# A change to a kernel

A Trainium2 kernel in raw Bass. Each change is traced through the code before it is run; then its result is given, and at the end why.

## The inputs

From the reference program:

~~~python
D_MODEL = 1024
BATCH = 1
SEQ = 256
DEPTH = 1
GRID_W = 64
CTX_LEN = 256
N_MIXERS = 2
MIXER_GDN = 0
MIXER_POOL = 1
N_DIRS = 2
GDN_HEADS = 8
GDN_HEAD_DIM = 128
GDN_KEY_DIM = GDN_HEADS * GDN_HEAD_DIM
GDN_VALUE_DIM = GDN_HEADS * GDN_HEAD_DIM
GDN_QKV_DIM = 2 * GDN_KEY_DIM + GDN_VALUE_DIM
GDN_AB_DIM = N_DIRS * 2 * GDN_HEADS
GDN_PROJ_DIM = GDN_QKV_DIM + GDN_VALUE_DIM + GDN_AB_DIM
CONV_W = 5
CHUNK = 64
POOL_WINDOWS = (2, 4, 8, 16)
POOL_GROUPS = len(POOL_WINDOWS)
POOL_GROUP_DIM = D_MODEL // POOL_GROUPS
N_EXPERTS = 16
EC_CAPACITY_FACTOR = 2
D_EXPERT = 2048
N_MOD = 6
RMS_EPS = 1e-6
DEPTH_2 = 2
Q_BLOCK = 128
D_RNN = 1024
N_RNN_BLOCKS = 8
RNN_BLOCK = D_RNN // N_RNN_BLOCKS
CONV_WIDTH = 4
LRU_C = 8.0
N_HEADS = 16
HEAD_DIM = 64
D_ATTN = N_HEADS * HEAD_DIM
D_FF = 2816
EPS = 1e-6
N_BRANCH = 2
OFF_LRU_X = 0
OFF_LRU_G = OFF_LRU_X + D_RNN
OFF_Q = OFF_LRU_G + D_RNN
OFF_K = OFF_Q + D_ATTN
OFF_V = OFF_K + D_ATTN
OFF_F = OFF_V + D_ATTN
def setup_inputs(seed=0):
    out = dict(first_inputs(seed))
    for name, value in second_inputs(seed + 1).items():
        if name != "x":
            out[name + "_2"] = value
    return out
def setup_inputs(seed=0):
    import zlib
    import numpy as np
    out = dict(_drawn_inputs(seed))
    spreads = {}
    factors = {'ctx': 4.091,
     'c_ctx': 8.0,
     'b_mod': 2.801,
     'norm_mix_g': 8.0,
     'norm_ffn_g': 8.0,
     'gdn_o_gain': 8.0,
     'g_ffn1_2': 4.462,
     'g_mix_2': 4.825,
     'b_gate_2': 8.0,
     'conv_b_2': 2.822,
     'b_a_2': 26.841,
     'b_x_2': 8.0,
     'g_q_2': 8.0,
     'g_k_2': 8.0,
     'g_ffn2_2': 5.088}
    for name, (base, spread) in spreads.items():
        noise = np.random.default_rng([zlib.crc32(name.encode()), seed]).standard_normal(out[name].shape)
        drawn = base * np.exp(spread * noise) if base else spread * noise
        out[name] = __import__('jax').numpy.asarray(drawn.astype(out[name].dtype))
    for name, factor in factors.items():
        out[name] = (out[name] * factor).astype(out[name].dtype)
    return out
~~~

## The kernel

This version passes the check below. Parts that the changes do not touch are left out, as marked.

~~~python
import math
from contextlib import ExitStack
import concourse.bass as bass
from concourse import mybir
ALU = mybir.AluOpType
ACT = mybir.ActivationFunctionType
F32 = mybir.dt.float32
AX_X = mybir.AxisListType.X
P = 128
D = 1024
KC = D // P
T = 256
# ... lines 13 to 23 left out
LAYERS = 2
FF = 2816
FC = FF // P
AH = 16
HD = 64
# ... lines 29 to 34 left out
C_BD = 6
C_CAUSAL = 7
# ... lines 37 to 44 left out
        self.per = per_turn
        self.sem = {n: ctx.enter_context(nc.semaphore(f"{stage}_{n}")) for n in per_turn}
        self.made = {n: 0 for n in per_turn}
    def next(self, name):
        self.made[name] += 1
        return self.sem[name]
    def value(self, turn, name, count):
        return turn * self.per[name] + count
    def close(self, turns=1):
# ... lines 54 to 57 left out
        self.per = per_turn
        self.sem = {n: ctx.enter_context(nc.semaphore(f"{stage}_{n}")) for n in per_turn}
        self.made = {n: 0 for n in per_turn}
    def next(self, name):
        self.made[name] += 1
        return self.sem[name]
    def at(self, turn, name, count=None):
# ... lines 65 to 68 left out
def first_block_mixer(nc, env, ctx, tiles):
    a = env.inputs
    def sb(name, shape):
        return tiles.enter_context(nc.sbuf_tensor(name, shape, F32))
    const = env.const
    ident = const[:, C_ID, :]
    ones = const[:, C_ONES, :]
    ring = env.ring
    ps = env.ps
# ... lines 78 to 118 left out
    S, W, vs, vn = (space[:, 2048 + 512 * n:2560 + 512 * n].rearrange("p (x c) -> p x c", x=4) for n in range(4))
# ... lines 120 to 165 left out
    env.mix = pr
    env.oT = oT
    env.s_wo = s_wo
    env.s_h1 = s_h1
    env.s_hp = s_hp
    env.mixer_sems = [*rt.sem.values(), *hd.sem.values(), *pr.sem.values(), s_vec, s_x, s_ab, s_mod, *s_w, *s_wo, s_fsw, s_fsr, s_inw, s_xl, s_yl, s_h1, s_hp]
# ... lines 172 to 190 left out
        rows = [("c", 8), ("c_ctx", 8), ("b_mod", 48), ("norm_mix_g", 8), ("norm_ffn_g", 8), ("final_g", 8),
                ("gdn_o_gain", 1)]
        at = 0
# ... lines 194 to 311 left out
                        pe.wait_ge(pre.sem["xn"], 4)
# ... lines 313 to 748 left out
    def vector(dve):
# ... lines 750 to 766 left out
            nc.vector.tensor_scalar(xrow[:, t, :], xrow[:, t, :], stat[:, 0, t:t + 1], None, ALU.mult).then_inc(pre.next("xn"), 1)
# ... lines 768 to 855 left out
        def pair(p):
            hb, par = last_head(p), p % 2
# ... lines 858 to 880 left out
                        nc.vector.tensor_copy(S[:, x, :], ps[4 + x][:, 0:P]).then_inc(pr.next("S"), 1)
                    else:
                        nc.vector.scalar_tensor_tensor(S[:, x, :], S[:, x, :], gtexp[:, 2 * p + hh, d, t:t + 1], ps[4 + x][:, 0:P], ALU.mult, ALU.subtract).then_inc(pr.next("S"), 1)
# ... lines 884 to 973 left out
    def gpsimd(pool):
        nc.gpsimd.memset(cact[:], 0.0).then_inc(pre.next("zeroed"), 1)
        pool.wait_ge(env.slab_free, 2)
        nc.gpsimd.memset(env.wrp, 0.0).then_inc(rt.next("wrp_zero"), 1)
        nc.gpsimd.memset(Y, 0.0)
        nc.gpsimd.memset(X, 0.0).then_inc(pre.next("zeroed"), 1)
        pool.wait_ge(env.slab_free, EARLY_MOD)
        for p in range(PAIRS):
            if p:
                pool.wait_ge(s_inw, 32 * p)
            flat = R.rearrange("p i j -> p (i j)")
            nc.gpsimd.memset(flat, 0.0).then_inc(pr.next("r_zero"), 1)
            pool.wait_ge(s_fsr, 32 * (p + 1))
            pool.wait_ge(pr.sem["r_zero"], pr.at(p, "r_zero"))
            nc.gpsimd.tensor_copy(F[32:64], RT[32:64].rearrange("p i j -> p j i")).then_inc(pr.next("f_low"), 1)
            pool.wait_ge(pr.sem["f_low"], pr.at(p, "f_low", 1))
            nc.gpsimd.memset(flat[:, 0:1024:33], 1.0).then_inc(pr.next("fs"), 1)
            for j in range(31):
                m, n = 31 - j, j + 1
                pool.wait_ge(pr.sem["fs"], pr.at(p, "fs", 2 * j + 1))
                t = outer[:, 0:m * n].rearrange("p (m n) -> p m n", m=m)
                nc.gpsimd.tensor_tensor(t, F[:, j + 1:, j:j + 1].to_broadcast((64, m, n)), R[:, j:j + 1, 0:n].to_broadcast((64, m, n)), ALU.mult).then_inc(pr.next("fs"), 1)
                pool.wait_ge(pr.sem["fs"], pr.at(p, "fs", 2 * j + 2))
                i = nc.gpsimd.tensor_tensor(R[:, j + 1:, 0:n], R[:, j + 1:, 0:n], t, ALU.subtract)
                if j < 30:
                    i.then_inc(pr.next("fs"), 1)
                else:
                    i.then_inc(pr.next("f_low"), 1)
            pool.wait_ge(pr.sem["f_low"], pr.at(p, "f_low"))
            nc.gpsimd.tensor_copy(RT, R.rearrange("p i j -> p j i")).then_inc(pr.next("inverses"), 1)
    def close():
# ... lines 1005 to 1009 left out
GATE_UP_DOWN = (("g", 0), ("u", 0), ("g", 1), ("u", 1), ("g", 2), ("u", 2), ("g", 3), ("u", 3),
# ... lines 1011 to 1014 left out
def expert_slab(env, e, i):
    kind, j = GATE_UP_DOWN[i]
# ... lines 1017 to 1021 left out
def first_block_moe(nc, env, ctx, tiles):
    a = env.inputs
    def sb(name, shape):
        return tiles.enter_context(nc.sbuf_tensor(name, shape, F32))
    const, ring, ps, hT, modT, vec = env.const, env.ring, env.ps, env.hT, env.modT, env.vec
    ident = const[:, C_ID, :]
# ... lines 1028 to 1032 left out
    more = sb("slab_ring_more", [P, NRE - NR, SLAB])
# ... lines 1034 to 1045 left out
    pick = sb("one_hot", [P, NT, EXPERTS, CAP])
# ... lines 1047 to 1060 left out
    env.m_h2 = pre.sem["m_h2"]
    env.lvecs = ex.sem["lvecs"]
    ROW_BANK = (5, 6, 7, 0, 1, 2, 3, 4)
# ... lines 1064 to 1088 left out
    def sync(sp):
        rows = layer_rows()
# ... lines 1091 to 1106 left out
    def tensor(pe):
# ... lines 1108 to 1150 left out
        for e in range(EXPERTS):
            pe.wait_ge(pre.sem["ranks"], 2 * max(e + 1, 2))
            q = e % 4
            one = const[:, C_SLOT, 95 - e // 4:127 - e // 4]
# ... lines 1155 to 1262 left out
    def vector(dve):
        def link(ins):
            ins.then_inc(pre.next("m_self"), 1)
            dve.wait_ge(pre.sem["m_self"], pre.made["m_self"])
# ... lines 1267 to 1287 left out
        for e in range(EXPERTS):
# ... lines 1289 to 1292 left out
            row = ps[ROW_BANK[e // 2]][:, (e % 2) * T:(e % 2 + 1) * T]
# ... lines 1294 to 1344 left out
        env.weighted = weighted
    def gpsimd(pool):
        nc.gpsimd.memset(env.rows[:], 0.0).then_inc(pre.next("rows_zero"), 1)
        pool.wait_ge(pre.sem["beat_ps"], EXPERTS)
        nc.gpsimd.memset(hid[:, 0:P], 0.0).then_inc(pre.next("zeroed"), 1)
    def close():
# ... lines 1351 to 1379 left out
V_FFN, V_MIX, V_BG, V_CW, V_CB, V_BA, V_BX, V_LAM, V_GQ, V_GK, V_BF, NVL = (0, 96), 8, 16, 32, 64, 72, 80, 88, 104, 105, 106, 107
def layer_slab(env, layer, i):
    name, how, at, n = LAYER_PLAN[i]
# ... lines 1383 to 1394 left out
def second_block(nc, env, out, ctx):
    def sb(name, shape):
        return ctx.enter_context(nc.sbuf_tensor(name, shape, F32))
    const, ring, ps, hT, vec = env.const, env.ring, env.ps, env.hT, env.vec
    ident = const[:, C_ID, :]
# ... lines 1400 to 1406 left out
    qn = sb("qnT", [P, KC, T])
    kn = sb("knT", [P, KC, T])
# ... lines 1409 to 1414 left out
    ug = gl
    sqn = r
    sqb = r[:].rearrange("p (b n) t -> p b (n t)", n=2)
    oT = qn
    rnb = sb("rnorms", [P, 512])
# ... lines 1420 to 1435 stand in the diff
        "yl_ps": 1, "ml": 2, "m": 8})
    spare = [ring[:, slot, :] for slot in (0, 5, 1)]
    assert set((0, 5, 1)).isdisjoint(range(FIRST_SLOT, FIRST_SLOT + NRD))
    wsum = [[spare[par][:, 1024 * i:1024 * (i + 1)].rearrange("p (k n) -> p k n", k=4) for i in range(4)] for par in range(2)]
    wsum_down = [[spare[par][:, 1024 * i:1024 * (i + 1)].rearrange("p (k n) -> p k n", k=2) for i in range(4)] for par in range(2)]
    xsum = [spare[2][:, 512 * i:512 * (i + 1)].rearrange("p (k n) -> p k n", k=4) for i in range(4)]
    hsum = [[spare[2][:, 2048 + 1024 * par + 256 * i:2048 + 1024 * par + 256 * (i + 1)].rearrange("p (k n) -> p k n", k=2) for i in range(4)] for par in range(2)]
    down_kept = [xr[:, 2 * i:2 * i + 2, :].rearrange("p a (b t) -> p (a b) t", b=2) for i in range(4)]
    DOWN_AT = [sum(DOWN[:d]) for d in range(len(DOWN))]
# ... lines 1445 to 1450 stand in the diff
    J_11, J_22, J_12 = range(1, 4)
# ... lines 1452 to 1478 left out
    W_P1, W_P5, W_P6, W_P2, W_P7, W_P3 = range(1, 7)
    K_P1, K_P5, K_U2 = range(1, 4)
    J_21 = 4
    tail_x = (gl, oT, oT, xr, xr)
    tail_xsum = [([kn[:].rearrange("p k (h t) -> p (k h) t", h=2)[:, 4 * i:4 * i + 4, :] for i in range(4)], [r[:].rearrange("p k (h t) -> p (k h) t", h=2)[:, 4 * i:4 * i + 4, :] for i in range(4)], xsum)[set_] for set_ in (0, 1, 1, 2, 2)]
    tail_set = (0, 1, 1, 2, 2)
    tail_kept = [[spare[2][:, 2048 + 1024 * par + 256 * i:2048 + 1024 * par + 256 * (i + 1)].rearrange("p (j t) -> p j t", j=2) for i in range(3)] for par in range(2)]
    V_BANKS = ((0, 1, 7), (2, 3, 7))
    QK_BANKS = ((2, 3, 7), (0, 1, 6), (2, 3, 7))
    QK_PAR = (1, 0, 1)
    def qk_up_at(q, event):
        return 61 + 6 * q + event
    def qk_joined_at(q, event):
        return 30 + 4 * q + event
# ... lines 1493 to 1496 left out
    def qk_quarter(q, i, t):
        tile = kn if q else qn
# ... lines 1499 to 1550 left out
    def tensor(pe):
        for l in range(LAYERS):
# ... lines 1553 to 1568 left out
                        pe.wait_ge(ly.sem["nred"], ly.value(l, "nred", 2 * n + 2))
# ... lines 1570 to 1578 left out
                    pe.wait_ge(ly.sem["ug"], ly.value(l, "ug", 8 * n + k + 1))
# ... lines 1580 to 1585 left out
                pe.wait_ge(ly.sem["xn"], ly.value(l, "xn", 8 * n + 8))
# ... lines 1587 to 1598 left out
            def ffn(n):
# ... lines 1600 to 1612 left out
                        pe.wait_ge(ly.sem["gate_sc"], ly.value(l, "gate_sc", 2 * n + 2))
                    elif s > 2:
                        pe.wait_ge(ly.sem["joined"], ly.value(l, "joined", joined_at(n, s - 2, J_12)))
# ... lines 1616 to 1634 left out
                    pe.wait_ge(ly.sem["joined"], ly.value(l, "joined", joined_at(n, s, J_22)))
                    used(product(X, w[:, 4:8, 256:512], T4))
                pe.wait_ge(ly.sem["hid"], ly.value(l, "hid", hid_at(n, UP - 2)))
                for d, nk in enumerate(DOWN):
# ... lines 1639 to 1645 left out
                    for m in LAST_ORDER if last else (2, 1, 5, 6, 7, 3, 4):
# ... lines 1647 to 1656 left out
                                                     start=(d == 0 and j == 0 and k == 0), stop=(last and k == kh - 1), skip_group_check=True)
                        if last and m != LAST_ORDER[-1]:
# ... lines 1659 to 1669 stand in the diff
                T1, T2, T3, T4 = xsum
                X, Y, Z = (ps[b][:, 0:T] for b in QK_BANKS[q])
# ... lines 1672 to 1677 left out
                def summed(event):
                    pe.wait_ge(ly.sem["wsums"], ly.value(l, "wsums", qk_wsum_at(q, event)))
                    if q == 0:
                        pe.wait_ge(ly.sem["xsums"], ly.value(l, "xsums", v_xsum_at(event)))
                def copied(event):
                    pe.wait_ge(ly.sem["up_copy"], ly.value(l, "up_copy", qk_copied_at(q, event)))
                if q == 1:
                    pe.wait_ge(ly.sem["q_sc"], ly.value(l, "q_sc", 2))
                elif q == 2:
                    pe.wait_ge(ly.sem["joined"], ly.value(l, "joined", qk_joined_at(0, J_21)))
# ... lines 1688 to 1699 stand in the diff
                summed(4)
                copied(K_P5)
                product(Y, S4, uT[:, 4:8, P:]).then_inc(ly.next("up_ps"), 1)
                pe.wait_ge(ly.sem["joined"], ly.value(l, "joined", qk_joined_at(q, J_22)))
                used(product(X, w[:, 4:8, 256:512], T4))
            first_slab(1, "qk_ps")
            for q in range(3):
                qk_slab(q)
            pe.wait_ge(ly.sem["joined"], ly.value(l, "joined", qk_joined_at(1, J_11)))
            w = take()
            for k in range(KC):
                i = nc.tensor.matmul(ps[6][0:AH, 0:T], w[:, k * AH:(k + 1) * AH], uT[:, k, :], start=(k == 0), stop=(k == KC - 1))
            used(i)
            for s in range(2):
# ... lines 1714 to 1723 left out
                    pe.wait_ge(ly.sem["xsums"], ly.value(l, "xsums", v_xsum_at(event)))
# ... lines 1725 to 1737 stand in the diff
                pe.wait_ge(ly.sem["joined"], ly.value(l, "joined", v_joined_at(0, J_11) if s else qk_joined_at(2, J_11)))
# ... lines 1739 to 1745 left out
                pe.wait_ge(ly.sem["joined"], ly.value(l, "joined", v_joined_at(s, J_22)))
                used(product(X, T4, w[:, 4:8, 256:512]))
            def scores(p):
                if p:
                    pe.wait_ge(ly.sem["s_masked"], ly.value(l, "s_masked", p))
# ... lines 1751 to 1763 stand in the diff
                    pe.wait_ge(ly.sem["p_norm"], ly.value(l, "p_norm", p + 1))
                pe.wait_ge(ly.sem["pT"], ly.value(l, "pT", 2 * p + hh)) if p + hh else pe.wait_ge(ly.sem["cumt"], ly.value(l, "cumt", 1))
                for n in range(3):
                    i = nc.tensor.transpose(ps[6][:, n * P:(n + 1) * P], Sx[:, p % 2, hh, n * P:(n + 1) * P], ident)
                i.then_inc(ly.next("pT_ps"), 1)
            def heads_out(p):
# ... lines 1770 to 1772 left out
                for t in range(NT):
                    for hh in range(2):
                        h, r0 = 2 * p + hh, hh * HD
# ... lines 1776 to 1778 left out
            def last_pair_beside(x, before):
                w = take()
                for j in range(4):
# ... lines 1782 to 1785 left out
                    elif j == 2:
                        probs_transposed(7, 1)
                    elif j == 3:
# ... lines 1789 to 1792 left out
                    if j == 1:
                        i.then_inc(ly.next("yl_ps"), 1)
                used(i)
            pe.wait_ge(ly.sem["cum"], ly.value(l, "cum", 1))
            pe.wait_ge(ly.sem["qk_norm"], ly.value(l, "qk_norm", 8))
            for t in range(NT):
                i = nc.tensor.matmul(ps[6][:, t * AH:(t + 1) * AH], fg[0:AH, 1, t * P:(t + 1) * P], ident[0:AH, 0:AH], start=(t == 0), stop=True,
                                     skip_group_check=True)
            i.then_inc(ly.next("cumT_ps"), 1)
            def mix_slab(u):
# ... lines 1803 to 1818 left out
                    pe.wait_ge(ly.sem["joined"], ly.value(l, "joined", mix_joined_at(uu, event)))
                if u == 0:
                    pe.wait_ge(ly.sem["v_out"], ly.value(l, "v_out", 1))
                    pe.wait_ge(ly.sem["joined"], ly.value(l, "joined", v_joined_at(0, J_12)))
                elif u == 1:
                    pe.wait_ge(ly.sem["joined"], ly.value(l, "joined", v_joined_at(1, J_12)))
# ... lines 1825 to 1841 left out
                    pe.wait_ge(ly.sem["v_out"], ly.value(l, "v_out", 2))
# ... lines 1843 to 1865 left out
                            pe.wait_ge(ly.sem["joined"], ly.value(l, "joined", mix_joined_at(2, J_12 if b < 2 else J_21)))
# ... lines 1867 to 1878 left out
                pe.wait_ge(ly.sem["joined"], ly.value(l, "joined", mix_joined_at(7 if b else 6, J_12 if b else J_21)))
# ... lines 1880 to 1911 left out
                pe.wait_ge(ly.sem["joined"], ly.value(l, "joined", tail_joined_at(v, J_22)))
                used(product(X, w[:, 4:8, 256:512], T4))
            pe.wait_ge(ly.sem["joined"], ly.value(l, "joined", mix_joined_at(7, J_21)))
            pe.wait_ge(ly.sem["s_masked"], ly.value(l, "s_masked", 8))
# ... lines 1916 to 1920 left out
            pe.wait_ge(ly.sem["joined"], ly.value(l, "joined", tail_joined_at(0, J_21)))
            tail_slab(2)
            pe.wait_ge(ly.sem["joined"], ly.value(l, "joined", tail_joined_at(1, J_21)))
            pe.wait_ge(ly.sem["m"], ly.value(l, "m", 4))
            tail_slab(3)
            pe.wait_ge(ly.sem["joined"], ly.value(l, "joined", tail_joined_at(2, J_21)))
# ... lines 1927 to 1937 left out
    S_QK, S_F, S_V, S_LX, S_LG0, S_WA, S_WX, S_LG1, S_G, S_LO, S_AO, S_WO = 17, 21, 22, 24, 26, 27, 28, 29, 30, 34, 36, 38
    def bank_of_run(l, name, b, first_slab, before=0):
# ... lines 1940 to 1942 left out
    def through(l, i):
        return l * LAYER_SLABS + SLABS_BEFORE + i + 1
    def two(ap):
        return ap.rearrange("p (k t) -> p k t", k=2)
    def scalar(act):
        act.wait_ge(env.lvecs, 1)
        for l in range(LAYERS):
            vl = vall[:, l, :]
# ... lines 1951 to 1957 left out
                        act.wait_ge(ly.sem["nsq"], k // 2 + 1)
                        nc.scalar.activation(rnx[:, 0:2], sqn[:, k, 0:2], ACT.Copy).then_inc(ly.next("nred"), 1)
                        act.wait_ge(ly.sem["nred"], k // 4 + 1)
                act.wait_ge(ly.sem["nsum_ps"], 1)
# ... lines 1962 to 1964 left out
            def norm(n):
                for c in range(4):
                    act.wait_ge(ly.sem["res"], ly.value(l, "res", 4 * (n - 1) + c + 1))
                    if n == 2:
                        dst, src = sqn[:, 2 * c:2 * c + 2, :], hT[:, 2 * c:2 * c + 2, :]
                    else:
                        i, t = QUARTERS[c]
                        dst, src = sqn[:, 4 * i:4 * i + 4, t * P:(t + 1) * P], quarter_of_h(i, t)
                    nc.scalar.activation(dst, src, ACT.Square).then_inc(ly.next("nsq"), 1)
                act.wait_ge(ly.sem["nsum_ps"], ly.value(l, "nsum_ps", n + 1))
                nc.scalar.activation(rnb[:, 0:T], ps[(3, 3, 7)[n]][:, 0:T], ACT.Sqrt, bias=env.eps[:, 0:1], scale=1.0 / D).then_inc(ly.next("nroot"), 1)
            def ffn(n):
                for b in range(2):
                    act.wait_ge(ly.sem["gate_sc"], ly.value(l, "gate_sc", 2 * n + b + 1))
                    nc.scalar.activation(hid[:, 2 * b:2 * b + 2, :], hid[:, 2 * b:2 * b + 2, :], ACT.Silu).then_inc(ly.next("gate_act"), 1)
                for s in range(1, UP):
# ... lines 1981 to 1984 left out
                    def gate_joined(i, t, event):
                        gate, dst = quarter(s, i, t)
                        if gate:
                            act.wait_ge(ly.sem["joined"], ly.value(l, "joined", joined_at(n, s, event)))
                            nc.scalar.activation(dst, dst, ACT.Silu).then_inc(ly.next("gate_act"), 1)
# ... lines 1990 to 1996 left out
                    gate, dst = quarter(s, 1, 0)
                    if gate:
                        act.wait_ge(env.slab_free, through(l, S_UP[n] + s))
                        nc.scalar.activation(dst, X, ACT.Silu).then_inc(ly.next("gate_act"), 1)
                act.wait_ge(ly.sem["down_ps"], ly.value(l, "down_ps", 6 * n + 1))
# ... lines 2002 to 2006 left out
            act.wait_ge(ly.sem["lam_x"], ly.value(l, "lam_x", 1))
# ... lines 2008 to 2024 stand in the diff
                made, bank = ((W_P1, 0), (W_P6, 0), (W_P5, 1))[which]
                act.wait_ge(ly.sem["up_ps"], ly.value(l, "up_ps", qk_up_at(q, made)))
                nc.scalar.activation(tail_kept[QK_PAR[q]][which], two(ps[QK_BANKS[q][bank]][:, 0:T]), ACT.Copy).then_inc(ly.next("up_copy"), 1)
            qk_squares(0)
            qk_squares(1)
# ... lines 2030 to 2038 stand in the diff
                dst = tail_kept[s % 2][which]
                made, bank = ((W_P1, 0), (W_P6, 0), (W_P5, 1))[which]
                act.wait_ge(ly.sem["up_ps"], ly.value(l, "up_ps", v_up_at(s, made)))
                nc.scalar.activation(dst.rearrange("p j t -> p (j t)"), ps[V_BANKS[s][bank]][:, 0:T], ACT.Copy).then_inc(ly.next("up_copy"), 1)
# ... lines 2043 to 2052 stand in the diff
                src = fg[0:AH, 0, :] if n == 0 else fg[0:AH, 1, :]
                nc.scalar.activation(fg[0:AH, 1, :], src, f, scale=s, bias=b).then_inc(ly.next("f_act"), 1)
                act.wait_ge(ly.sem["f_act"], ly.value(l, "f_act", n + 1))
# ... lines 2056 to 2065 stand in the diff
                i.then_inc(ly.next("s_exp"), 1)
            def probs_out(p, hh):
# ... lines 2068 to 2072 left out
            def lx_out(b):
                act.wait_ge(ly.sem["joined"], ly.value(l, "joined", mix_joined_at(b // 2, (J_12, J_21)[b % 2])))
                for j in range(2):
                    n = 2 * b + j
                    i = nc.scalar.activation(xr[:, n, :], r[:, n, :], ACT.Identity,
                                             scale=vl[:, V_CW + 24 + n:V_CW + 25 + n], bias=vl[:, V_CB + n:V_CB + n + 1])
                i.then_inc(ly.next("xr0"), 1)
            def lg_out(b):
                act.wait_ge(ly.sem["joined"], ly.value(l, "joined", mix_joined_at(2 + b // 2, (J_12, J_21)[b % 2])))
                nc.scalar.activation(gl[:, 2 * b:2 * b + 2, :], gl[:, 2 * b:2 * b + 2, :], ACT.Gelu_apprx_tanh).then_inc(ly.next("lgelu"), 1)
            def rx_out(which):
                dst, bias, name, dn, s = ((r, V_BA, "ra_ps", "r", S_WA), (ig, V_BX, "ix_ps", "i", S_WX))[which]
# ... lines 2085 to 2096 left out
                    act.wait_ge(ly.sem["joined"], ly.value(l, "joined", mix_joined_at(4 + v, (J_12, J_21)[half])))
# ... lines 2098 to 2156 left out
    def vector(dve):
        for l in range(LAYERS):
            vl = vall[:, l, :]
            def link(ins):
                ins.then_inc(ly.next("l_self"), 1)
                dve.wait_ge(ly.sem["l_self"], ly.made["l_self"])
            def first_gained(k):
                dve.wait_ge(env.m_h2, k + 1)
                nc.vector.tensor_scalar(ug[:, k, :], hT[:, k, :], env.gain0[:, 1, k:k + 1], None, ALU.mult).then_inc(ly.next("ug"), 1)
# ... lines 2166 to 2169 left out
                    nc.vector.tensor_scalar(ug[:, k, :], hT[:, k, :], gain[:, k:k + 1], None, ALU.mult).then_inc(ly.next("ug"), 1)
# ... lines 2171 to 2182 left out
                        dve.wait_ge(ly.sem["nsq"], ly.value(l, "nsq", 4 * n + (2 if n == 2 else 3) * (1 - half) + 4 * half))
                        i = nc.vector.tensor_tensor(sqn[:, 4 * half:4 * half + 2, :], sqn[:, 4 * half:4 * half + 2, :], sqn[:, 4 * half + 2:4 * half + 4, :], ALU.add)
                    i.then_inc(ly.next("nred"), 1)
                    dve.wait_ge(ly.sem["nred"], ly.value(l, "nred", 2 * n + 1))
                    nc.vector.tensor_tensor(sqn[:, 0:2, :], sqn[:, 0:2, :], sqn[:, 4:6, :], ALU.add).then_inc(ly.next("nred"), 1)
# ... lines 2188 to 2193 left out
                dve.wait_ge(ly.sem["nroot"], ly.value(l, "nroot", n + 1))
                link(nc.vector.reciprocal(rnb[:, 0:T], rnb[:, 0:T]))
                for k in range(KC):
                    nc.vector.tensor_tensor(uT[:, k, :], ug[:, k, :], rnb[:, 0:T], ALU.mult).then_inc(ly.next("xn"), 1)
# ... lines 2198 to 2200 left out
                    dve.wait_ge(ly.sem["xn"], ly.value(l, "xn", 16))
# ... lines 2202 to 2220 left out
                dve.wait_ge(ly.sem["xn"], ly.value(l, "xn", 16 * n + 8))
# ... lines 2222 to 2259 left out
            def ffn(n):
                for b in range(2):
                    dve.wait_ge(*bank_of_run(l, "up_ps", b, S_UP[n], 169 * n))
                    nc.vector.tensor_tensor(hid[:, 2 * b:2 * b + 2, :], two(ps[b][:, :]), rn2, ALU.mult).then_inc(ly.next("gate_sc"), 1)
                for s in range(1, UP):
                    X, Y, Z = (two(ps[3 * (s % 2) + i][:, 0:T]) for i in range(3))
                    p1, u2, p5 = kept[s % 2]
                    def joined(i, t, event, produced, copied, src, own):
                        gate, dst = quarter(s, i, t)
                        dve.wait_ge(ly.sem["up_ps"], ly.value(l, "up_ps", up_at(n, s, produced)))
                        dve.wait_ge(ly.sem["up_copy"], ly.value(l, "up_copy", copied_at(n, s, copied)))
                        nc.vector.tensor_tensor(dst if gate else own, src, own, ALU.add).then_inc(ly.next("joined"), 1)
# ... lines 2272 to 2282 left out
                    gate, dst = quarter(s, 1, 0)
# ... lines 2284 to 2355 left out
            for b in range(2):
                dve.wait_ge(*bank_of_run(l, "qk_ps", b, S_QK))
                nc.vector.tensor_tensor(qn[:, 2 * b:2 * b + 2, :], two(ps[b][:, :]), rn2, ALU.mult).then_inc(ly.next("q_sc"), 1)
            def v_wsums(s, first):
# ... lines 2360 to 2363 left out
                if first:
                    dve.wait_ge(env.full[layer_slot(i)], full_at(l, i))
                    dve.wait_ge(env.slab_free, through(l, S_QK + 2 + s))
# ... lines 2367 to 2373 left out
            def v_joined(s, i, t, made, copied, bank, own):
                dve.wait_ge(ly.sem["up_ps"], ly.value(l, "up_ps", v_up_at(s, made)))
                dve.wait_ge(ly.sem["up_copy"], ly.value(l, "up_copy", v_copied_at(s, copied)))
                nc.vector.tensor_tensor(v_quarter(s, i, t), ps[V_BANKS[s][bank]][:, 0:T], tail_kept[s % 2][own].rearrange("p j t -> p (j t)"), ALU.add).then_inc(ly.next("joined"), 1)
# ... lines 2378 to 2389 stand in the diff
                    dve.wait_ge(env.slab_free, through(l, S_QK + 1 + q))
                    ins = nc.vector.tensor_copy(qk_quarter(q, i, t), src)
                else:
                    dve.wait_ge(ly.sem["up_ps"], ly.value(l, "up_ps", qk_up_at(q, made)))
                    dve.wait_ge(ly.sem["up_copy"], ly.value(l, "up_copy", qk_copied_at(q, copied)))
                    ins = nc.vector.tensor_tensor(qk_quarter(q, i, t), src, tail_kept[QK_PAR[q]][own], ALU.add)
                ins.then_inc(ly.next("joined"), 1)
            for q in range(3):
                if q < 2:
# ... lines 2399 to 2418 stand in the diff
            v_wsums(1, False)
# ... lines 2420 to 2428 stand in the diff
                A11, A21, A12, A22 = (w[:, 4 * h:4 * h + 4, f * 256:(f + 1) * 256] for h in range(2) for f in range(2))
                S1, S2, S3, S4 = wsum[u % 2]
                if first:
                    dve.wait_ge(env.full[layer_slot(i)], full_at(l, i))
                    dve.wait_ge(env.slab_free, through(l, MIX_SLAB[u - 2] if u >= 2 else S_V + u))
# ... lines 2434 to 2440 left out
            def mix_joined(u, i, t, made, copied, bank, own):
                src = two(ps[MIX_BANKS[u % 2][bank]][:, 0:T])
                if own is None:
                    dve.wait_ge(env.slab_free, through(l, MIX_SLAB[u]))
                    ins = nc.vector.tensor_copy(mix_quarter(u, i, t), src)
                else:
                    dve.wait_ge(ly.sem["up_ps"], ly.value(l, "up_ps", mix_up_at(u, made)))
                    dve.wait_ge(ly.sem["up_copy"], ly.value(l, "up_copy", mix_copied_at(u, copied)))
                    ins = nc.vector.tensor_tensor(mix_quarter(u, i, t), src, tail_kept[u % 2][own], ALU.add)
# ... lines 2450 to 2455 left out
            def taps(b):
                dve.wait_ge(ly.sem["xr0"], ly.value(l, "xr0", b + 1))
                for j in range(3):
                    o = 3 - j
                    for m in range(2):
                        n = 2 * b + m
                        i = nc.vector.scalar_tensor_tensor(xr[:, n, o:T], r[:, n, 0:T - o], vl[:, V_CW + 8 * j + n:V_CW + 8 * j + n + 1], xr[:, n, o:T], ALU.mult, ALU.add)
                    if j < 2:
                        link(i)
                    else:
                        i.then_inc(ly.next("xr"), 1)
            def masked(p):
                dve.wait_ge(ly.sem["s_ps"], ly.value(l, "s_ps", p + 1))
# ... lines 2469 to 2478 stand in the diff
                link(nc.vector.reduce_max(m[:, 0, 1, :], sx[:, :, P:384], AX_X))
                nc.vector.tensor_scalar(m[:, 1], m[:, 0], -1.0, None, ALU.mult).then_inc(ly.next("s_max"), 1)
            def normed(p):
                sx, m = Sx[:, p % 2], mx[:, p % 2]
                dve.wait_ge(ly.sem["s_exp"], ly.value(l, "s_exp", p + 1))
                link(nc.vector.reciprocal(m[:, 2], m[:, 2]))
                nc.vector.tensor_tensor(sx[:, :, 0:P], sx[:, :, 0:P], m[:, 2, 0, :].unsqueeze(2).to_broadcast((P, 2, P)), ALU.mult)
                nc.vector.tensor_tensor(sx[:, :, P:384], sx[:, :, P:384], m[:, 2, 1, :].unsqueeze(2).to_broadcast((P, 2, 2 * P)), ALU.mult).then_inc(ly.next("p_norm"), 1)
# ... lines 2487 to 2497 left out
            dve.wait_ge(ly.sem["cumT_ps"], ly.value(l, "cumT_ps", 1))
# ... lines 2499 to 2552 left out
            def tail_joined(v, i, t, event, made, copied, src, own):
# ... lines 2554 to 2563 left out
                if v >= 3:
                    ins = nc.vector.tensor_tensor(hT[:, c:c + 2, cols], own, hT[:, c:c + 2, cols], ALU.add)
                    if event >= J_12:
                        ins.then_inc(ly.next("res"), 1)
                elif v == 0:
                    ins = nc.vector.tensor_tensor(gates[:, c:c + 2, cols], own, gates[:, c:c + 2, cols], ALU.mult)
                    if event == J_21:
                        ins.then_inc(ly.next("joined"), 1)
                else:
                    g = gates[:, 8 + c:10 + c, cols]
                    ins = nc.vector.tensor_tensor(g, own, g, ALU.mult)
# ... lines 2575 to 2607 left out
            for b in range(2):
                dve.wait_ge(*bank_of_run(l, "yl_ps", b, S_LO))
                nc.vector.tensor_tensor(gates[:, 2 * b:2 * b + 2, :], gates[:, 2 * b:2 * b + 2, :], two(ps[b][:, :]), ALU.mult).then_inc(ly.next("ml"), 1)
# ... lines 2611 to 2623 left out
            norm(2)
            ffn(1)
# ... lines 2626 to 2634 stand in the diff
    env = Env()
    env.inputs = inputs
    with ExitStack() as ctx:
        env.ctx = ctx
        def sb(name, shape):
            return ctx.enter_context(nc.sbuf_tensor(name, shape, F32))
        env.const = sb("const_masks", [P, N_SHARED, P])
# ... lines 2642 to 2657 left out
        env.slab_free = env.ctx.enter_context(nc.semaphore("slab_free"))
# ... lines 2659 to 2668 left out
        dense, dense_close = second_block(nc, env, out, ctx)
        with nc.Block() as block:
# ... lines 2671 to 2681 left out
            def _(act):
                mixer[2](act)
                moe[2](act)
                dense[2](act)
            @block.vector
            def _(dve):
                mixer[3](dve)
                moe[3](dve)
                dense[3](dve)
            @block.gpsimd
# ... lines 2692 to 2697 stand in the diff
def constants():
    import numpy as np
# ... lines 2700 to 2726 left out
def kernel(**inputs):
# ... lines 2728 to 2733 left out
    for name in _INS:
        arrays[f"in_{name}"] = _np.ascontiguousarray(inputs[name])
        aps[name] = nc.dram_tensor(f"in_{name}", arrays[f"in_{name}"].shape, _mybir.dt.float32, kind="ExternalInput").ap()
    arrays["in_masks"] = constants()
    aps["const"] = nc.dram_tensor("in_masks", arrays["in_masks"].shape, _mybir.dt.float32, kind="ExternalInput").ap()
# ... lines 2739 to 2742 left out
~~~

## The check

Each version is built for the chip and then run in the instruction-level simulator with its race detector on. The run must end, and the outputs must be finite and agree with the reference within bounds. A version can fail by a data race, a semaphore race, a deadlock, NaN or inf, wrong values, a read of memory that it has not written, or a refusal by the build. The simulator fills memory that was never written with NaN and refuses most reads of bytes that still belong to an earlier tile.

## Change 1, to the kernel above

~~~diff
--- before.py
+++ after.py
@@ -1420,16 +1420,17 @@
     rnx = sb("first_rnorm", [P, T])
     pT = (sb("probsT", [P, 384])[:], env.router[:])
     fg = sb("forget", [64 + AH, 3, T])
+    frow_dram = nc.dram_tensor("forget_rows", (LAYERS, AH, T), F32, kind="Internal").ap()
     cumt = sb("cum_tokens", [P, NT, AH])
     mx = sb("attn_stats", [P, 2, 3, NT, 2])
     xrow = r[:].rearrange("p k t -> p (k t)")
     s_out = env.s_out
     pre = Signals(nc, ctx, "out", {"first_sum_ps": 0, "first_root": 0, "first_self": 0, "first_x": 0, "outT_ps": 0, "out_rows": 0, "out_rows_a": 0})
     ly = Signals(nc, ctx, "layer", {
-        "l_self": 86, "lam_x": 1, "ug": 24, "gate_sc": 4, "down_ps": 12, "q_sc": 2, "nsq": 12, "nsum_ps": 3, "nred": 6, "nroot": 3, "xn": 24,
+        "l_self": 78, "lam_x": 1, "ug": 24, "gate_sc": 4, "down_ps": 12, "q_sc": 2, "nsq": 12, "nsum_ps": 3, "nred": 6, "nroot": 3, "xn": 24,
         "up_ps": 230, "gate_act": 40, "hid": 44, "xsums": 72, "wsums": 200, "up_copy": 116, "joined": 128, "res": 12,
-        "qk_ps": 1, "qk_sq": 8, "qk_sum_ps": 8, "qk_root": 8, "qk_norm": 8, "v_out": 2,
-        "f_in": 1, "f_act": 3, "cum": 1, "cumT_ps": 1, "cumt": 1,
+        "qk_ps": 1, "qk_sq": 8, "qk_rec": 4, "qk_spread": 4, "pick": 4, "qk_sum_ps": 4, "qk_root": 4, "qk_norm": 8, "v_out": 2,
+        "f_in": 1, "f_act": 3, "cum": 1, "f_mask": 16, "cumT_ps": 1, "cumt": 1,
         "xr0": 4, "xr": 4, "ra_ps": 3, "r": 4, "ix_ps": 3, "i": 4, "lgelu": 4, "gate": 8,
         "lam": 1, "ix": 4, "lru_act": 4, "lru": 4,
         "s_ps": 8, "s_masked": 8, "s_max": 8, "s_exp": 8, "p_norm": 8, "pT_ps": 16, "pT": 16, "o_ps": 8, "o_out": 8,
@@ -1445,6 +1446,11 @@
     BANK = {1: 0, 6: 1, 2: 3, 5: 4, 3: 5, 4: 6, 7: 7}
     LAST_ORDER = (1, 6, 7, 2, 5, 3, 4)
     QUARTERS = ((0, 0), (1, 1), (0, 1), (1, 0))
+    frow = [rnb[:].rearrange("p (h t) -> p h t", h=2), spare[2][:, 2048:4096].rearrange("p (h n) -> p h n", h=2)[:, :, 768:1024]]
+    pick = rnb[:, T:T + P]
+    fdiag = rnx[:].rearrange("p (h t) -> p h t", h=2)
+    s_frow_out = ctx.enter_context(nc.semaphore("forget_rows_stored"))
+    s_frow = [ctx.enter_context(nc.semaphore(f"forget_rows_loaded{par}")) for par in range(2)]
     kept = [[gl[:, 4 * par + i, :].rearrange("p (j t) -> p j t", j=2) for i in range(3)] for par in range(2)]
     UP = 2 * FF // 512
     E_P1, E_P2, E_P6, E_P5, E_P7, E_P3 = range(1, 7)
@@ -1659,11 +1665,22 @@
                             i.then_inc(ly.next("down_ps"), 1)
                     used(i)
             ffn(0)
-            def qk_sums(b):
-                pe.wait_ge(ly.sem["qk_sq"], ly.value(l, "qk_sq", b + 1))
-                if b >= 2:
-                    pe.wait_ge(ly.sem["qk_root"], ly.value(l, "qk_root", b - 1))
-                nc.tensor.matmul(ps[4 + b % 2][:, :], const[:, C_BD, :], sqb[:, b % 2, :], start=True, stop=True).then_inc(ly.next("qk_sum_ps"), 1)
+            def qk_sums(q):
+                pe.wait_ge(ly.sem["qk_sq"], ly.value(l, "qk_sq", 2 * q + 2))
+                if q:
+                    pe.wait_ge(ly.sem["qk_norm"], ly.value(l, "qk_norm", 2 * q))
+                for g in range(4):
+                    i = nc.tensor.matmul(ps[4][32 * g:32 * g + 32, 0:T], const[:, C_BD, 48:80], sqb[:, g // 2, (g % 2) * T:(g % 2 + 1) * T],
+                                         start=True, stop=True, skip_group_check=True)
+                i.then_inc(ly.next("qk_sum_ps"), 1)
+            def qk_spread(q):
+                if q == 0:
+                    pe.wait_ge(ly.sem["pick"], ly.value(l, "pick", 4))
+                pe.wait_ge(ly.sem["qk_rec"], ly.value(l, "qk_rec", q + 1))
+                for g in range(4):
+                    i = nc.tensor.matmul(ps[5 - g // 2][:, (g % 2) * T:(g % 2 + 1) * T], pick[32 * g:32 * g + 32, :], rnb[32 * g:32 * g + 32, 0:T],
+                                         start=(g % 2 == 0), stop=True, skip_group_check=True)
+                i.then_inc(ly.next("qk_spread"), 1)
             def qk_slab(q):
                 w = take().rearrange("p (k n) -> p k n", k=KC)
                 S1, S2, S3, S4 = wsum[QK_PAR[q]]
@@ -1688,12 +1705,12 @@
                 product(X, w[:, 0:4, 0:256], uT[:, 0:4, 0:P], start=True).then_inc(ly.next("up_ps"), 1)
                 summed(1)
                 product(Y, S1, T1, start=True).then_inc(ly.next("up_ps"), 1)
-                qk_sums(2 * q)
+                qk_sums(q)
                 summed(2)
                 copied(K_P1)
                 product(X, S2, T2).then_inc(ly.next("up_ps"), 1)
                 product(Z, w[:, 4:8, 0:256], uT[:, 4:8, 0:P], start=True).then_inc(ly.next("up_ps"), 1)
-                qk_sums(2 * q + 1)
+                qk_spread(q)
                 summed(3)
                 copied(K_U2)
                 product(X, S3, T3).then_inc(ly.next("up_ps"), 1)
@@ -1725,13 +1742,13 @@
                 def copied(event):
                     pe.wait_ge(ly.sem["up_copy"], ly.value(l, "up_copy", v_copied_at(s, event)))
                 if s == 0:
-                    qk_sums(6)
+                    qk_sums(3)
                 pe.wait_ge(ly.sem["joined"], ly.value(l, "joined", qk_joined_at(1 + s, J_21)))
                 product(X, uT[:, 0:4, 0:P], w[:, 0:4, 0:256], start=True).then_inc(ly.next("up_ps"), 1)
-                if s == 0:
-                    qk_sums(7)
                 summed(1)
                 product(Y, T1, S1, start=True).then_inc(ly.next("up_ps"), 1)
+                if s == 0:
+                    qk_spread(3)
                 summed(2)
                 copied(K_P1)
                 product(X, T2, S2).then_inc(ly.next("up_ps"), 1)
@@ -1751,13 +1768,8 @@
                 for lo, hi, q0 in ((0, P, 0), (P, 384, P)):
                     for hh in range(2):
                         r0 = hh * HD
-                        nc.tensor.matmul(ps[4 + hh][:, lo:hi], qn[r0:r0 + HD, p, q0:q0 + P], kn[r0:r0 + HD, p, 0:hi - lo],
-                                         start=(lo == 0), stop=False, skip_group_check=True)
-                for lo, hi in ((0, P), (P, 384)):
-                    for hh in range(2):
-                        r0 = hh * HD
-                        row = ident[r0:r0 + AH, r0 + 2 * p + hh:r0 + 2 * p + hh + 1].to_broadcast((AH, P))
-                        i = nc.tensor.matmul(ps[4 + hh][:, lo:hi], row, fg[r0:r0 + AH, 2, 0:hi - lo], start=False, stop=True, skip_group_check=True)
+                        i = nc.tensor.matmul(ps[4 + hh][:, lo:hi], qn[r0:r0 + HD, p, q0:q0 + P], kn[r0:r0 + HD, p, 0:hi - lo],
+                                             start=(lo == 0), stop=True, skip_group_check=True)
                 i.then_inc(ly.next("s_ps"), 1)
             def probs_transposed(p, hh):
                 if hh == 0:
@@ -2008,17 +2020,15 @@
             nc.scalar.activation(lam[:, 2, :], lam[:, 1, :], ACT.Exp).then_inc(ly.next("lru_act"), 1)
             ffn(0)
             norm(1)
-            def qk_root(b):
-                act.wait_ge(ly.sem["qk_sum_ps"], ly.value(l, "qk_sum_ps", b + 1))
-                if b >= 1:
-                    act.wait_ge(ly.sem["qk_norm"], ly.value(l, "qk_norm", b))
-                nc.scalar.activation(rnb[:], ps[4 + b % 2][:, :], ACT.Sqrt, bias=env.eps[:, 0:1], scale=1.0 / HD).then_inc(ly.next("qk_root"), 1)
+            def qk_root(q):
+                act.wait_ge(ly.sem["qk_sum_ps"], ly.value(l, "qk_sum_ps", q + 1))
+                nc.scalar.activation(rnb[:, 0:T], ps[4][:, 0:T], ACT.Sqrt, bias=env.eps[:, 0:1], scale=1.0 / HD).then_inc(ly.next("qk_root"), 1)
             def qk_squares(b):
                 if b < 2:
                     act.wait_ge(ly.sem["q_sc"], ly.value(l, "q_sc", b + 1))
                 else:
                     act.wait_ge(ly.sem["joined"], ly.value(l, "joined", qk_joined_at(b // 2 - 1, (J_12, J_21)[b % 2])))
-                    act.wait_ge(ly.sem["qk_sum_ps"], ly.value(l, "qk_sum_ps", b - 1))
+                    act.wait_ge(ly.sem["qk_sum_ps"], ly.value(l, "qk_sum_ps", b // 2))
                 x = (qn if b < 4 else kn)[:, 2 * (b % 4):2 * (b % 4) + 2, :].rearrange("p k t -> p (k t)")
                 nc.scalar.activation(sqb[:, b % 2, :], x, ACT.Square).then_inc(ly.next("qk_sq"), 1)
             def qk_copied(q, which):
@@ -2030,9 +2040,8 @@
             for q in range(3):
                 qk_copied(q, 0)
                 qk_copied(q, 2)
-                qk_root(2 * q)
+                qk_root(q)
                 qk_copied(q, 1)
-                qk_root(2 * q + 1)
                 qk_squares(2 * q + 2)
                 qk_squares(2 * q + 3)
             def v_copied(s, which):
@@ -2043,10 +2052,9 @@
             def v_last(s):
                 act.wait_ge(env.slab_free, through(l, S_V + s))
                 nc.scalar.activation(v_quarter(s, 1, 0), ps[V_BANKS[s][0]][:, 0:T], ACT.Copy).then_inc(ly.next("v_out"), 1)
-            qk_root(6)
+            qk_root(3)
             v_copied(0, 0)
             v_copied(0, 2)
-            qk_root(7)
             v_copied(0, 1)
             act.wait_ge(ly.sem["f_in"], ly.value(l, "f_in", 1))
             for n, (f, s, b) in enumerate(((ACT.Abs, 1.0, 0.0), (ACT.Exp, -1.0, 0.0), (ACT.Ln, 1.0, 1.0))):
@@ -2056,10 +2064,21 @@
             v_last(0)
             v_copied(1, 0)
             v_copied(1, 2)
+            act.wait_ge(ly.sem["cum"], ly.value(l, "cum", 1))
+            nc.scalar.dma_start(frow_dram[l], fg[0:AH, 2, :]).then_inc(s_frow_out, 16)
             v_copied(1, 1)
+            def rows_in(p):
+                rows = frow_dram[l:l + 1, 2 * p:2 * p + 2, :].rearrange("o h t -> o (h t)").to_broadcast((P, 2 * T))
+                nc.scalar.dma_start(frow[p % 2], rows.rearrange("p (h t) -> p h t", h=2)).then_inc(s_frow[p % 2], 16)
+            act.wait_ge(s_frow_out, 16 * (l + 1))
+            act.wait_ge(ly.sem["qk_norm"], ly.value(l, "qk_norm", 8))
+            rows_in(0)
+            rows_in(1)
             v_last(1)
             def exps(p):
                 act.wait_ge(ly.sem["s_max"], ly.value(l, "s_max", p + 1))
+                if p + 2 < AH // 2:
+                    rows_in(p + 2)
                 for hh in range(2):
                     for t, (lo, hi) in enumerate(((0, P), (P, 384))):
                         i = nc.scalar.activation(Sx[:, p % 2, hh, lo:hi], Sx[:, p % 2, hh, lo:hi], ACT.Exp, bias=mx[:, p % 2, 1, t, hh:hh + 1], accum_out=mx[:, p % 2, 2, t, hh:hh + 1])
@@ -2378,12 +2397,14 @@
             def gates_in():
                 dve.wait_ge(env.slab_free, through(l, S_F))
                 nc.vector.tensor_scalar(fg[0:AH, 0, :], ps[6][0:AH, 0:T], vl[0:AH, V_BF:V_BF + 1], None, ALU.add).then_inc(ly.next("f_in"), 1)
+            def qk_reciprocal(q):
+                dve.wait_ge(ly.sem["qk_root"], ly.value(l, "qk_root", q + 1))
+                nc.vector.reciprocal(rnb[:, 0:T], rnb[:, 0:T]).then_inc(ly.next("qk_rec"), 1)
             def qk_normed(b):
-                dve.wait_ge(ly.sem["qk_root"], ly.value(l, "qk_root", b + 1))
-                link(nc.vector.reciprocal(rnb[:], rnb[:]))
+                dve.wait_ge(ly.sem["qk_spread"], ly.value(l, "qk_spread", b // 2 + 1))
                 dst, g = (qn, V_GQ) if b < 4 else (kn, V_GK)
                 x = dst[:, 2 * (b % 4):2 * (b % 4) + 2, :]
-                nc.vector.scalar_tensor_tensor(x, x, vl[:, g:g + 1], two(rnb[:]), ALU.mult, ALU.mult).then_inc(ly.next("qk_norm"), 1)
+                nc.vector.scalar_tensor_tensor(x, x, vl[:, g:g + 1], two(ps[5 - b % 2][:, :]), ALU.mult, ALU.mult).then_inc(ly.next("qk_norm"), 1)
             def qk_joined(q, i, t, made, copied, bank, own):
                 src = two(ps[QK_BANKS[q][bank]][:, 0:T])
                 if own is None:
@@ -2399,20 +2420,22 @@
                     qk_wsums(q + 1, True)
                 else:
                     v_wsums(0, True)
-                qk_normed(2 * q)
-                qk_normed(2 * q + 1)
+                qk_reciprocal(q)
                 qk_joined(q, 0, 0, W_P2, K_P1, 2, 0)
                 if q < 2:
                     qk_wsums(q + 1, False)
                 else:
                     v_wsums(0, False)
+                qk_normed(2 * q)
                 qk_joined(q, 1, 1, W_P7, K_P5, 0, 2)
+                qk_normed(2 * q + 1)
                 qk_joined(q, 0, 1, W_P3, K_U2, 1, 1)
                 qk_joined(q, 1, 0, None, None, 0, None)
             gates_in()
+            qk_reciprocal(3)
             qk_normed(6)
+            v_joined(0, 0, 0, W_P2, K_P1, 2, 0)
             qk_normed(7)
-            v_joined(0, 0, 0, W_P2, K_P1, 2, 0)
             v_joined(0, 1, 1, W_P7, K_P5, 0, 2)
             v_joined(0, 0, 1, W_P3, K_U2, 1, 1)
             v_wsums(1, True)
@@ -2420,9 +2443,7 @@
             dve.wait_ge(ly.sem["f_act"], ly.value(l, "f_act", 3))
             link(nc.vector.scalar_tensor_tensor(fg[0:AH, 0, :], fg[0:AH, 0, :], 0.0, fg[0:AH, 1, :], ALU.min, ALU.subtract))
             link(nc.vector.tensor_tensor_scan(fg[0:AH, 1, :], const[0:AH, C_ONES2:C_ONES2 + 2, :].rearrange("p a b -> p (a b)"), fg[0:AH, 0, :], 0.0, ALU.mult, ALU.add))
-            for r0 in (0, HD):
-                i = nc.vector.tensor_scalar(fg[r0:r0 + AH, 2, :], fg[0:AH, 1, :], -1.0, None, ALU.mult)
-            i.then_inc(ly.next("cum"), 1)
+            nc.vector.tensor_scalar(fg[0:AH, 2, :], fg[0:AH, 1, :], -1.0, None, ALU.mult).then_inc(ly.next("cum"), 1)
             def mix_wsums(u, first):
                 i = MIX_SLAB[u]
                 w = ring[:, layer_slot(i), :].rearrange("p (k n) -> p k n", k=KC)
@@ -2469,10 +2490,11 @@
                 if p >= 2:
                     dve.wait_ge(ly.sem["pT_ps"], ly.value(l, "pT_ps", 2 * (p - 1)))
                 sx, m = Sx[:, p % 2], mx[:, p % 2]
+                dve.wait_ge(ly.sem["f_mask"], ly.value(l, "f_mask", 2 * p + 2))
                 for hh in range(2):
                     h = 2 * p + hh
-                    nc.vector.scalar_tensor_tensor(sx[:, hh, 0:P], ps[4 + hh][:, 0:P], cumt[:, 0, h:h + 1], const[:, C_CAUSAL + 1, :], ALU.add, ALU.add)
-                    i = nc.vector.scalar_tensor_tensor(sx[:, hh, P:384], ps[4 + hh][:, P:384], cumt[:, 1, h:h + 1], const[:, C_CAUSAL:C_CAUSAL + 2, :].rearrange("p a b -> p (a b)"), ALU.add, ALU.add)
+                    nc.vector.scalar_tensor_tensor(sx[:, hh, 0:P], ps[4 + hh][:, 0:P], cumt[:, 0, h:h + 1], fdiag[:, hh, :], ALU.add, ALU.add)
+                    i = nc.vector.scalar_tensor_tensor(sx[:, hh, P:384], ps[4 + hh][:, P:384], cumt[:, 1, h:h + 1], frow[p % 2][:, hh, :], ALU.add, ALU.add)
                 i.then_inc(ly.next("s_masked"), 1)
                 dve.wait_ge(ly.sem["s_masked"], ly.value(l, "s_masked", p + 1))
                 nc.vector.reduce_max(m[:, 0, 0, :], sx[:, :, 0:P], AX_X)
@@ -2626,9 +2648,26 @@
         for half in range(2):
             dve.wait_ge(pre.sem["outT_ps"], half + 1)
             nc.vector.tensor_copy(xrow[:, half * 512:(half + 1) * 512], ps[half][:, :]).then_inc(pre.next("out_rows"), 1)
+    def gpsimd(pool):
+        for l in range(LAYERS):
+            pool.wait_ge(env.slab_free, through(0, 0)) if l == 0 else pool.wait_ge(ly.sem["s_masked"], ly.value(l - 1, "s_masked", AH // 2))
+            for g in range(4):
+                rows = slice(32 * g, 32 * g + 32)
+                one = ident[rows, rows].rearrange("p (h n) -> p h n", h=2)[:, :, 0:1].to_broadcast((32, 2, HD))
+                nc.gpsimd.tensor_copy(pick[rows, :].rearrange("p (h n) -> p h n", h=2), one).then_inc(ly.next("pick"), 1)
+            for p in range(AH // 2):
+                rows = frow[p % 2]
+                mask = const[:, C_CAUSAL + 1, :].unsqueeze(1).to_broadcast((P, 2, P))
+                pool.wait_ge(s_frow[p % 2], 16 * (4 * l + p // 2 + 1))
+                if p == 0:
+                    pool.wait_ge(env.slab_free, through(l, S_V))
+                if p:
+                    pool.wait_ge(ly.sem["s_masked"], ly.value(l, "s_masked", p))
+                nc.gpsimd.tensor_tensor(fdiag, rows[:, :, 0:P], mask, ALU.add).then_inc(ly.next("f_mask"), 1)
+                nc.gpsimd.tensor_tensor(rows[:, :, P:2 * P], rows[:, :, P:2 * P], mask, ALU.add).then_inc(ly.next("f_mask"), 1)
     def close():
         ly.close(LAYERS)
-    return (sync, tensor, scalar, vector), close
+    return (sync, tensor, scalar, vector, gpsimd), close
 class Env:
     pass
 def build(nc, inputs, out):
@@ -2692,6 +2731,7 @@
             def _(pool):
                 mixer[4](pool)
                 moe[4](pool)
+                dense[4](pool)
         mixer_close()
         moe_close()
         dense_close()
~~~

### Trace

1. The hunks, in order.
- Declarations: Internal DRAM `forget_rows`; `l_self` 86 to 78; new `qk_rec`, `qk_spread`, `pick`, `f_mask`; `qk_sum_ps` and `qk_root` 8 to 4.
- Views: `frow[0]` over `rnb`, `frow[1]` in ring slot 1, `pick` at `rnb[:, 256:384]`, `fdiag` over `rnx`, three DMA semaphores.
- PE: `qk_sums(q)` gives 32-row sums in bank 4; `qk_spread(q)` broadcasts into banks 5 and 4; their calls move in the qk and v slabs; the bias matmuls of `scores` go.
- Scalar: four roots instead of eight, one store, row loads.
- Vector: split reciprocal and norm, a single `cum` write, `masked` reads `fdiag` and `frow`.
- Pool: new `gpsimd` body, registered as `dense[4]`.

2. Counts. The old `qk_normed` linked once for each of 8 blocks, so 86-8=78. `pick` is 4 per layer, `f_mask` is 2*8=16, `qk_rec` and `qk_spread` are 4 each. `qk_norm` stays 8. `cum` still increments once. All agree with the table.

3. Values of the sums. `const[:, C_BD, 48:80]` is [128,32] and straddles column 64 of the block-diagonal mask. In each 32-row output, rows 0-15 hold the head on partitions 0-63 and rows 16-31 the other. Groups g=0,1 take the two 256-column halves of `sqb[:,0]`, g=2,3 those of `sqb[:,1]`. The four start=True matmuls write quadrants 0..3 of bank 4. The zero region is bank x written quadrants, so none clears another, and different column tiles may share a bank. All 128 rows are written before `Sqrt` reads them.

4. Values of the spread. `ident[rows, rows]` viewed [32,2,16] and cut at 0:1 gives columns 0 and 16, broadcast to 64. So `pick[32g]` is 1 over columns 0-63 and `pick[32g+16]` over 64-127. The product puts the right reciprocal on each half. Groups 0,1 land in bank 5 and 2,3 in bank 4; `ps[5 - b % 2]` reads bank 5 for even b. The second group of a bank has start=False on columns whose bits the first cleared, so it overwrites.

5. Are two row tiles in one bank a collision? g=0 uses rows 0-31 and g=1 rows 32-63, both writing bank 5 and all quadrants at different columns, with nothing between. The Trainium skill's PSUM page says that TensorE writes from different row tiles of one mode into one bank x quadrant can collide on silicon. Its TensorE page gives in-order start and completion, which does not remove that overlap. So this is a genuine chip hazard. The column ranges are disjoint and the queue is one, so there is no byte conflict; whether the simulator models row-tile concurrency is not shown. This stays open as a risk.

6. Bank 4 and 5 reuse. q=0: `qk_sums` waits `qk_sq` 2, root reads bank 4, reciprocal follows, `qk_spread` waits `qk_rec` 1 and may overwrite bank 4. q=1: sums wait `qk_norm` 2, after both spread banks are read. q=3: sums wait `qk_norm` 6. `scores` comes after the PE wait on `qk_norm` 8. The qk banks are 2,3,7 and 0,1,6, disjoint from 4 and 5.

7. `rnb` reuse. `qk_root(q+1)` overwrites columns 0-255 after `qk_sum_ps` q+2, posted by PE after spread q; matmuls complete in order. Removing the root's `qk_norm` wait is covered, as the norm now reads PSUM. Root 0 sits behind `qk_sq` 2, hence `q_sc` 2, after the `rn2` reads. `sqb`: squares b=2,3 wait `qk_sum_ps` 1, and b=6,7 wait 3. This holds.

8. Deadlock at q=0. PE issues P1, P5, sums; Scalar copies P1 and P5, then root; Vector does the reciprocal; PE issues P6, P2, spread. Spread needs Pool's `pick` copies and, from Vector, only the reciprocal, which precedes every Vector wait on P2. Scalar copies P6 after root, and PE needs it only after spread. The middle trip q=1 needs norms 0 and 1, which Vector reaches once spread 0 is done. For q=3, PE sums wait squares 6,7, which wait on qk slab 2's joins only; root 3 precedes the v copies and P5 of v precedes spread 3. No cycle.

9. `cum` on Scalar. It waits after `v_copied(1, 2)`. Vector reaches `cum` past the v joins of slab 0 and `v_wsums(1, False)`, whose copies Scalar made earlier, and `f_act` 3, also earlier. `v_copied(1, 1)`, issued later, feeds only slab 1 events. The left-out wsums lines predate this; nothing printed ties them to that copy.

10. DRAM trip. `fg[0:AH, 2, :]` is stored after `cum`; loads wait `s_frow_out` at 16*(l+1), the full count of one DMA per layer. The load takes heads 2p, 2p+1 and broadcasts 512 floats to 128 partitions, fitting both `frow` shapes.

11. `s_frow` parity. Pool waits 16*(4l+p//2+1): 16 for p=0,1, 32 for p=2, 64 for p=7, and 80 for p=0 of layer 1. Could load p+2 satisfy the wait for p? It is issued after `s_max` p+1, which follows `masked(p)`, which follows `f_mask` 2p+2 and so pool's wait. No shared in-flight count. The same chain protects row overwrites: `s_max` follows a wait on `s_masked` p+1.

12. Aliases. `frow[1]` occupies 2816:3072 and 3840:4096 of slot 1. `tail_kept` ends at 2816 and 3840; `xsum` ends at 2048. Only the fourth piece of each `hsum` overlaps, used in ffn(0) before `qk_norm` 8 and in ffn(1) after `masked(7)`. `rows_in(0)` overwrites `pick` after `qk_norm` 8, past the last spread. Layer 1's `pick` waits all 8 `s_masked` of layer 0, while norm(2) touches `rnb[:, 0:T]` only. Uses of `rnb` in left-out lines cannot be judged. For layer 0, `through(0, 0)` requires PE's first slab, behind the `ug` waits and `m_h2`. `fdiag` waits slab `S_V`, long after the first norm.

13. Masks. Pool p waits `s_masked` p before rewriting `fdiag`. It adds the triangle to a separate copy for queries 0-127, and in place to keys 128-255 for the second half. The old first block was `const[C_CAUSAL]`, which must be zero for keys 0-127 against queries 128-255; its contents are left out. Vector's wait counts both pool increments. The pool operands are all SBUF; each Vector instruction here has one PSUM tensor.

14. Removed bias matmuls. They accumulated -cum; `frow` now adds the same value with the same head index. Their replacement keeps start at lo==0 in each bank, and the second range finds clear bits. The partition-64 copy of `fg` has no printed reader left.

15. Forecast: the semaphore chains and values close. The riskiest new access is `ps[5 - g // 2]` written from two row tiles, where queue order and disjoint columns cover the bytes but not silicon concurrency. The riskiest new buffer, `frow`, is closed by `dve.wait_ge(ly.sem["f_mask"], ...)`. A pass is expected, with a bank conflict as the main alternative.

Verdict before the run: it passes the check (chance of passing: 66 in 100).

### Result

The version failed with a data race.

~~~text
PsumBankConflict: PSUM bank conflict (core 0): PE WRITE(bank5) and the earlier PE WRITE(bank5) both use PSUM bank 5, partitions 0-31, and nothing orders them: the earlier instruction is PE instruction #5119 and engine PE is only synchronized with PE instructions through #5102. PSUM collision: two Tensor Engine matmuls from different row tiles (stationary operands at SBUF partitions 0 and 32, tiling mode 32x128) write the same PSUM bank quadrant (partitions 0-127 and 0-127) without ordering. The PE array runs different row tiles of one tiling mode concurrently; on trn2 this is NRT error 1004 (PSUM_COLLISION) at 4 or more fp32 columns per matmul and silently wrong sums at 1-2 columns.
Prior Instruction I-7113 :  PE Matmult wait:S[layer_qk_rec]>=1 out=[dt.float32@bank5_set:[[512, 128], [1, 256]]] in=[dt.float32@rnorms_set:[[512, 32], [1, 256]], dt.float32@rnorms_set+256:[[512, 32], [1, 128]]] start_tensor_calc=True stop_tensor_calc=True tile_size=(32, 128) tile_position=(0, 0) 
Current Instruction I-7114 :  PE Matmult out=[dt.float32@bank5_set+256:[[512, 128], [1, 256]]] in=[dt.float32@rnorms_set+16384:[[512, 32], [1, 256]], dt.float32@rnorms_set+16640:[[512, 32], [1, 128]]] start_tensor_calc=False stop_tensor_calc=True tile_size=(32, 128) tile_position=(32, 0) 
~~~

## Trying a fix

Step 5 found this: instructions I-7113 and I-7114 are g=0 and g=1 of `qk_spread`, row tiles at partitions 0 and 32, both in bank 5. Groups 2 and 3 repeat it in bank 4. Each bank's second write needs a completion wait on its first.

~~~diff
--- before.py
+++ after.py
@@ -1430,5 +1430,5 @@
         "l_self": 78, "lam_x": 1, "ug": 24, "gate_sc": 4, "down_ps": 12, "q_sc": 2, "nsq": 12, "nsum_ps": 3, "nred": 6, "nroot": 3, "xn": 24,
         "up_ps": 230, "gate_act": 40, "hid": 44, "xsums": 72, "wsums": 200, "up_copy": 116, "joined": 128, "res": 12,
-        "qk_ps": 1, "qk_sq": 8, "qk_rec": 4, "qk_spread": 4, "pick": 4, "qk_sum_ps": 4, "qk_root": 4, "qk_norm": 8, "v_out": 2,
+        "qk_ps": 1, "qk_sq": 8, "qk_rec": 4, "qk_spread": 8, "pick": 4, "qk_sum_ps": 4, "qk_root": 4, "qk_norm": 8, "v_out": 2,
         "f_in": 1, "f_act": 3, "cum": 1, "f_mask": 16, "cumT_ps": 1, "cumt": 1,
         "xr0": 4, "xr": 4, "ra_ps": 3, "r": 4, "ix_ps": 3, "i": 4, "lgelu": 4, "gate": 8,
@@ -1678,8 +1678,11 @@
                     pe.wait_ge(ly.sem["pick"], ly.value(l, "pick", 4))
                 pe.wait_ge(ly.sem["qk_rec"], ly.value(l, "qk_rec", q + 1))
-                for g in range(4):
-                    i = nc.tensor.matmul(ps[5 - g // 2][:, (g % 2) * T:(g % 2 + 1) * T], pick[32 * g:32 * g + 32, :], rnb[32 * g:32 * g + 32, 0:T],
-                                         start=(g % 2 == 0), stop=True, skip_group_check=True)
-                i.then_inc(ly.next("qk_spread"), 1)
+                for half in range(2):
+                    if half:
+                        pe.wait_ge(ly.sem["qk_spread"], ly.value(l, "qk_spread", 2 * q + 1))
+                    for g in (half, half + 2):
+                        i = nc.tensor.matmul(ps[5 - g // 2][:, half * T:(half + 1) * T], pick[32 * g:32 * g + 32, :], rnb[32 * g:32 * g + 32, 0:T],
+                                             start=(half == 0), stop=True, skip_group_check=True)
+                    i.then_inc(ly.next("qk_spread"), 1)
             def qk_slab(q):
                 w = take().rearrange("p (k n) -> p k n", k=KC)
@@ -2402,5 +2405,5 @@
                 nc.vector.reciprocal(rnb[:, 0:T], rnb[:, 0:T]).then_inc(ly.next("qk_rec"), 1)
             def qk_normed(b):
-                dve.wait_ge(ly.sem["qk_spread"], ly.value(l, "qk_spread", b // 2 + 1))
+                dve.wait_ge(ly.sem["qk_spread"], ly.value(l, "qk_spread", 2 * (b // 2) + 2))
                 dst, g = (qn, V_GQ) if b < 4 else (kn, V_GK)
                 x = dst[:, 2 * (b % 4):2 * (b % 4) + 2, :]
~~~

Groups 0 and 2 write banks 5 and 4; groups 1 and 3 start only after count 2q+1, posted by group 2 after group 0 in order. Four calls with two increments each give 8 per layer, and Vector waits for 2q+2 before either bank. The new wait depends on PE work already issued, so it adds no deadlock. A fault in the row loads or aliases that the first stop hid is the main remaining risk. Chance of passing: 76 in 100.

The patched version passed the check.

The run confirms that a completion wait between the two writes of each bank clears the conflict; it does not show the result on a chip, where the patched version was not run. The patch cures the fault in every call of `qk_spread`, for bank 4 as for bank 5. It gives up the overlap between the first pair of row tiles and the second: group 1 also waits for group 2, which writes another bank. No other printed place needs mending.

## Why change 1 failed

The rule is in the message and in the Trainium skill's PSUM page: different row tiles of one tiling mode may not write one bank x quadrant at the same time, and software must order them, whatever columns they use. A chip would be harmed: the skill's measurement is error 1004 at 4 or more fp32 columns, and each of these matmuls writes 256.

Before the change, the norm path contracted over all 128 partitions through `const[:, C_BD, :]`, so it had no row tiles to keep apart. In `scores`, `ps[4 + hh]` gave the row halves r0=0 and r0=64 separate banks, and it still does.

The trace in hindsight. Step 5 reached the exact pair and called it a genuine chip hazard. It then left the case open with "there is no byte conflict" and "whether the simulator models row-tile concurrency is not shown". That weighed bytes, although the rule goes by bank x quadrant. `pick[32 * g:32 * g + 32, :]` beside `ps[5 - g // 2]`, in a loop without a wait, was enough to forecast a failure.

Step 15 repeated the mistake by weighing "queue order and disjoint columns" as cover for the bytes and ranking the conflict below a pass. Step 4 is right that the second group overwrites where bits are clear, but that concerns accumulation, not concurrency.

Step 3 stands: the sums share one full-height row tile and differ only in column tile, which is allowed. Step 8 leaves out waits, among them these two. Vector reaches `qk_normed(1)` only after a join that also waits for P7 of slab 0, so spread 0 alone is not enough. Squares 6 and 7 wait for `qk_sum_ps` 3 as well as for joins of qk slab 2. Neither wait closes a cycle, since PE issues P7 and those sums without needing what stands behind them.

The counts in step 2 (78, 4, 16) and the column ranges in step 12 recount correctly. The patched version raises only `qk_spread`, from 4 to 8 per layer, because each call now increments it twice.

To carry over. When a change splits a contraction into matmuls whose operands start at different 32-partition rows, list the PSUM bank of each output; two row tiles of one tiling mode writing one bank x quadrant with no wait or explicit drain between them are a conflict, even with disjoint columns and in-order issue.
